# A change to a kernel

A Trainium2 kernel in Tile. Each change is traced through the code before it is run; then its result is given, and at the end why.

## The inputs

From the reference program:

~~~python
D_MODEL = 2048
BATCH = 1
SEQ = 256
DEPTH = 1
GRID_W = 64
EPS = 1e-6
ROPE_THETA = 10000.0
DA_HEADS = 4
DA_HEAD_DIM = 128
DA_WIDTH = DA_HEADS * 2 * DA_HEAD_DIM
Q_BLOCK = 128
NA_HEADS = 8
NA_HEAD_DIM = 128
NA_WIDTH = NA_HEADS * NA_HEAD_DIM
NA_KH_MAX = 8
NA_KW = 16
D_FF = 4 * D_MODEL
N_BRANCHES = 2
IN_SPLITS = [DA_WIDTH, DA_WIDTH, DA_WIDTH, NA_WIDTH, NA_WIDTH, NA_WIDTH, N_BRANCHES * D_MODEL]
IN_COLS = sum(IN_SPLITS)
kernel_name = "hybrid_diffattn_neighattn_gated_encoder"
_drawn_inputs = setup_inputs
def setup_inputs(seed: int = 0) -> dict:
    key = jax.random.key(seed)
    ks = jax.random.split(key, 20)
    f32 = jnp.float32
    def nrm(k, shape, scale):
        return jax.random.normal(k, shape, f32) * scale
    def gain(k, n):
        return 1.0 + 0.05 * jax.random.normal(k, (DEPTH, n), f32)
    return {
        "x": jax.random.normal(ks[0], (BATCH, SEQ, D_MODEL), f32),
        "w_in": nrm(ks[1], (DEPTH, D_MODEL, IN_COLS), D_MODEL ** -0.5),
        "w_branch_a": nrm(ks[2], (DEPTH, DA_WIDTH, D_MODEL), DA_WIDTH ** -0.5),
        "w_branch_b": nrm(ks[3], (DEPTH, NA_WIDTH, D_MODEL), NA_WIDTH ** -0.5),
        "w_out": nrm(ks[4], (DEPTH, D_MODEL, D_MODEL), D_MODEL ** -0.5),
        "norm_mix_pre": gain(ks[5], D_MODEL),
        "norm_mix_post": gain(ks[6], D_MODEL),
        "norm_mlp_pre": gain(ks[7], D_MODEL),
        "norm_mlp_post": gain(ks[8], D_MODEL),
        "lam_q1": nrm(ks[9], (DEPTH, DA_HEAD_DIM), 0.1),
        "lam_k1": nrm(ks[10], (DEPTH, DA_HEAD_DIM), 0.1),
        "lam_q2": nrm(ks[11], (DEPTH, DA_HEAD_DIM), 0.1),
        "lam_k2": nrm(ks[12], (DEPTH, DA_HEAD_DIM), 0.1),
        "subln_w": gain(ks[13], 2 * DA_HEAD_DIM),
        "na_rpb": nrm(ks[14], (DEPTH, NA_HEADS, 2 * NA_KH_MAX - 1, 2 * NA_KW - 1), 0.1),
        "w_up": nrm(ks[15], (DEPTH, D_MODEL, D_FF), D_MODEL ** -0.5),
        "w_down": nrm(ks[16], (DEPTH, D_FF, D_MODEL), D_FF ** -0.5),
    }
def setup_inputs(seed=0):
    import zlib
    import numpy as np
    out = dict(_drawn_inputs(seed))
    spreads = {}
    factors = {'na_rpb': 3.514}
    for name, (base, spread) in spreads.items():
        noise = np.random.default_rng([zlib.crc32(name.encode()), seed]).standard_normal(out[name].shape)
        drawn = base * np.exp(spread * noise) if base else spread * noise
        out[name] = __import__('jax').numpy.asarray(drawn.astype(out[name].dtype))
    for name, factor in factors.items():
        out[name] = (out[name] * factor).astype(out[name].dtype)
    return out
~~~

## The kernel

This version passes the check below.

~~~python
from contextlib import ExitStack, nullcontext
from functools import partial
import numpy as np
import concourse.bass as bass
import concourse.tile as tile
from concourse import mybir
from concourse.masks import make_identity
from concourse._compat import with_exitstack
F32 = mybir.dt.float32
F32R = mybir.dt.float32r
AF = mybir.ActivationFunctionType
ALU = mybir.AluOpType
AX = mybir.AxisListType
P = 128
D = 2048
T = 256
KD = D // P
DFF = 4 * D
HD = 128
EPS = 1e-6
LAMBDA_INIT = 0.8 - 0.6 * float(np.exp(-0.3 * 0))
SCALE = HD**-0.5
GRID_W = 64
NA_KW = 16
NEG = -1e30
NMM = 4
QA, KA, VA, QN, KN, VN, GA, GB = 0, 1024, 2048, 3072, 4096, 5120, 6144, 8192
TC = dict(schedule_with_timeline_sim=True)
@with_exitstack
def encoder_layer(ctx: ExitStack, tc: tile.TileContext, a, out):
    nc = tc.nc
    PSUM = bass.MemoryType.PSUM
    const = ctx.enter_context(tc.tile_pool(name="const", bufs=1))
    pages = ctx.enter_context(tc.tile_pool(name="pages", bufs=27))
    wp = ctx.enter_context(tc.tile_pool(name="wp", bufs=3))
    tmp = ctx.enter_context(tc.tile_pool(name="tmp", bufs=6))
    tiny = ctx.enter_context(tc.tile_pool(name="tiny", bufs=8))
    dram = ctx.enter_context(tc.tile_pool(name="dram", bufs=1, space=bass.MemoryType.DRAM))
    mm = ctx.enter_context(tc.tile_pool(name="mm", bufs=NMM, space=PSUM))
    ms = ctx.enter_context(tc.tile_pool(name="ms", bufs=8 - NMM, space=PSUM))
    def page(shape, dt, name):
        return pages.tile(shape, dt, tag="pg", name=name)
    def t1k(name):
        return tmp.tile([P, T], F32, tag="t1k", name=name)
    def t2k(name, dt=F32):
        return tmp.tile([P, 2, T], dt, tag="t2k", name=name, bufs=7)
    def bank(name, big=False):
        if big:
            return mm.tile([P, 512], F32, tag="mm", name=name)
        return ms.tile([P, 512], F32, tag="ms", name=name)
    def small(w, name):
        return tiny.tile([P, w], F32, tag=f"s{w}", name=name)
    def junk512(n):
        return tmp.tile([P, 2, T], F32, tag="t2k", name=n, bufs=7)
    def along_tokens(r, b, name):
        ps = bank(f"{name}_p")
        for t in range(2):
            dg = t1k(f"{name}_d{t}")
            nc.vector.tensor_scalar_mul(dg[:, :P], ident, r[:, t : t + 1])
            nc.tensor.matmul(ps[:, t * P : (t + 1) * P], ones, dg[:, :P], start=True, stop=True)
        nc.scalar.copy(b, ps[:, :T])
    def inv_rms(ss, n, name, r=None):
        w = ss.shape[1]
        ms_ = small(w, f"{name}_m")
        nc.vector.tensor_scalar(ms_, ss, 1.0 / n, EPS, op0=ALU.mult, op1=ALU.add)
        if r is None:
            r = small(w, f"{name}_r")
        nc.gpsimd.tensor_tensor(r, ms_, expo[:, :w], op=ALU.pow)
        return r
    last_load = [None]
    def load(src, k0, nk, c0, cw, name):
        raw = wp.tile([P, nk, cw], F32, tag="raw", name=f"{name}_w")
        view = src[k0 * P : (k0 + nk) * P, c0 : c0 + cw].rearrange("(k p) c -> p k c", p=P)
        last_load[0] = nc.sync.dma_start(raw, view).ins
        return raw
    def split(raw, name, pieces=2, after=(), then=None):
        _, nk, cw = raw.shape
        hi = wp.tile([P, nk, cw], F32R, tag="hi", name=f"{name}_h")
        lo = wp.tile([P, nk, cw], F32R, tag="lo", name=f"{name}_l")
        for s in range(pieces):
            part = (
                (slice(None), slice(s * nk // pieces, (s + 1) * nk // pieces))
                if nk > 1
                else (slice(None), slice(None), slice(s * cw // pieces, (s + 1) * cw // pieces))
            )
            with ExitStack() as order:
                for ins in after[s] if after else ():
                    order.enter_context(tc.issue_after(ins))
                nc.scalar.copy(hi[part], raw[part])
                nc.vector.tensor_sub(lo[part], raw[part], hi[part].bitcast(F32))
            if then:
                for k in range(s * nk // pieces, (s + 1) * nk // pieces):
                    then(k)
        return hi, lo
    def weight(src, k0, nk, c0, cw, name, after=()):
        return split(load(src, k0, nk, c0, cw, name), name, after=after)
    g_pre = const.tile([P, KD], F32, name="g_pre")
    nc.scalar.dma_start(g_pre, a["g_mix_pre"])
    ident = const.tile([P, P], F32, name="ident")
    make_identity(nc, ident)
    expo = const.tile([P, 4], F32, name="expo")
    nc.gpsimd.memset(expo, -0.5)
    ones = const.tile([P, P], F32, name="ones")
    nc.gpsimd.memset(ones, 1.0)
    xT = [page([P, 4, T], F32, f"xT{i}") for i in range(4)]
    first = [wp.tile([P, 4, 512], F32, tag="raw", name=f"first{i}_w") for i in range(3)]
    fv = [
        a["w_in"][i * 4 * P : (i + 1) * 4 * P, QA : QA + 512].rearrange("(k p) c -> p k c", p=P)
        for i in range(3)
    ]
    for k in range(4):
        nc.sync.dma_start(first[0][:, k], fv[0][:, k])
        nc.sync.dma_start(xT[0][:, k], a["xT"][:, k])
    for i in range(1, 4):
        for h in range(2):
            ks = slice(h * 2, h * 2 + 2)
            if i < 3:
                nc.sync.dma_start(first[i][:, ks], fv[i][:, ks])
            last_load[0] = nc.sync.dma_start(
                xT[i][:, ks], a["xT"][:, i * 4 + h * 2 : i * 4 + h * 2 + 2]
            ).ins
    g_mlp = const.tile([P, KD], F32, name="g_mlp")
    subln = const.tile([P, 2], F32, name="subln")
    cosT = const.tile([P, T], F32, name="cosT")
    sinT = const.tile([P, T], F32, name="sinT")
    lq = t2k("lq").rearrange("p a (b d) -> p (a b) d", d=HD)
    mask = const.tile([P, GRID_W], F32, name="mask")
    def small_inputs():
        nc.sync.dma_start(cosT, a["cosT"])
        nc.sync.dma_start(sinT, a["sinT"])
        for i, n in enumerate(("lam_q1", "lam_k1", "lam_q2", "lam_k2")):
            nc.sync.dma_start(lq[:, i], a[n].partition_broadcast(P))
        nc.sync.dma_start(subln, a["subln"])
        nc.sync.dma_start(mask, a["mask"])
        nc.sync.dma_start(g_mlp, a["g_mlp_pre"])
    pending = []
    chores = []
    pace = [1]
    def advance(n):
        if chores:
            with tc.issue_after(last_load[0]):
                chores.pop(0)()
        for _ in range(n):
            if pending:
                g = pending.pop(0)
                if next(g, None):
                    pending.append(g)
    def wgroup(src, c0, act, nk, evac, name, first=(), hook=None, mid=None, after={}, k_first=False, inner=None):
        ps = [bank(f"{name}_p{b}", True) for b in range(4)]
        def product(b, k, w):
            hi, lo = w
            cs = slice(b * P, (b + 1) * P)
            mv = act(k)
            nc.tensor.matmul(ps[b], hi[:, k % 4, cs], mv, start=(k == 0), stop=False)
            nc.tensor.matmul(
                ps[b][:, :T], lo[:, k % 4, cs], mv[:, :T], start=False, stop=(k == nk - 1)
            )
        for ch in range(nk // 4):
            ks = range(ch * 4, ch * 4 + 4)
            order = hook(ch) if hook else None
            advance(pace[0])
            if ch < len(first):
                w = split(
                    first[ch], f"{name}_{ch}", 4 if ch == 0 else 2, then=lambda k: x_part(ch * 4 + k)
                )
            else:
                w = weight(src, ch * 4, 4, c0, 512, f"{name}_{ch}", [after.get(ch, ())] * 2)
            if k_first and ch == 0:
                last = None
                for k in ks:
                    last = (inner(k) if inner else None) or last
                    with tc.issue_after(last) if last else nullcontext():
                        for b in range(4):
                            product(b, k, w)
            else:
                for b in range(4):
                    for k in ks:
                        product(b, k, w)
                    if ch == nk // 4 - 1:
                        if mid and b == 0:
                            mid()
                        evac(b, ps[b])
    def agroup(src, c0, stat, nk, evac, name, tail=1, between=None):
        ps = [bank(f"{name}_p{t}", True) for t in range(2)]
        def product(t, k, w):
            hi, lo = w
            sh, sl = stat(k, t)
            nc.tensor.matmul(ps[t], sh, hi[:, k % 4], start=(k == 0), stop=False)
            nc.tensor.matmul(ps[t], sh, lo[:, k % 4], start=False, stop=False)
            nc.tensor.matmul(ps[t], sl, hi[:, k % 4], start=False, stop=(k == nk - 1))
        n = nk // 4
        for ch in range(n - tail):
            advance(pace[0])
            w = weight(src, ch * 4, 4, c0, 512, f"{name}_{ch}")
            for t in range(2):
                for k in range(ch * 4, ch * 4 + 4):
                    product(t, k, w)
        advance(pace[0])
        ws = [weight(src, ch * 4, 4, c0, 512, f"{name}_{ch}") for ch in range(n - tail, n)]
        for t in range(2):
            last = None
            for i, k in enumerate(range((n - tail) * 4, nk)):
                if t and between:
                    last = between(i) or last
                with tc.issue_after(last) if last else nullcontext():
                    product(t, k, ws[i // 4])
            evac(t, ps[t])
    def halves(ps, name):
        r = t1k(f"{name}_r")
        nc.scalar.copy(r, ps[:, T:])
        s = t1k(f"{name}_s")
        nc.vector.tensor_add(s, ps[:, :T], r)
        return s
    hT = [page([P, 2, 512], F32R, f"hT{i}") for i in range(8)]
    def x_part(k):
        src = xT[k // 4][:, k % 4]
        d = hT[k // 2][:, k % 2]
        g = g_pre[:, k : k + 1]
        nc.scalar.activation(d[:, :T], src, AF.Copy, scale=g)
        nc.vector.scalar_tensor_tensor(
            d[:, T:], src, g, d[:, :T].bitcast(F32), op0=ALU.mult, op1=ALU.subtract
        )
    hmov = lambda k: hT[k // 2][:, k % 2]
    hstat = lambda k, t: (
        hT[k // 2][:, k % 2, t * P : (t + 1) * P],
        hT[k // 2][:, k % 2, T + t * P : T + (t + 1) * P],
    )
    rx = const.tile([P, 2], F32, name="rx")
    rxb = const.tile([P, T], F32, name="rxb")
    rxs = const.tile([P, 2], F32, name="rxs")
    lam = const.tile([P, 1], F32, name="lam")
    subs = const.tile([P, 2], F32, name="subs")
    bias = []
    NR = 7
    W = 2 * GRID_W - 1
    skew = dram.tile([8 * NR, GRID_W, W], F32, name="skew")
    ssx = const.tile([P, 8], F32, name="ssx")
    xp = []
    def x_rows(i):
        xt = page([P, 2, 512], F32, f"x_{i}")
        nc.sync.dma_start(
            xt, a["x"].rearrange("(t p) c -> p t c", p=P)[:, :, i * 512 : (i + 1) * 512]
        )
        xp.append(xt)
    def x_squares(i):
        for t in range(2):
            j = junk512("jx0").rearrange("p a b -> p (a b)")
            nc.scalar.activation(
                j, xp[i][:, t], AF.Square, accum_out=ssx[:, t * 4 + i : t * 4 + i + 1]
            )
    def row_scales():
        sx = small(2, "sx")
        nc.vector.tensor_reduce(sx, ssx.rearrange("p (t h) -> p t h", h=4), axis=AX.X, op=ALU.add)
        inv_rms(sx, D, "rx", rx)
        along_tokens(rx, rxb, "rxb")
        nc.vector.tensor_scalar_mul(rxs, rx, SCALE)
        nc.vector.tensor_mul(cosT, cosT, rxb)
        nc.vector.tensor_mul(sinT, sinT, rxb)
    def head_constants():
        lv = t2k("lv")
        lpv = lv[:, 0].rearrange("p (c d) -> p c d", c=2)
        nc.vector.tensor_mul(lpv, lq[:, 0::2], lq[:, 1::2])
        ls = small(2, "ls")
        nc.vector.tensor_reduce(ls, lpv, axis=AX.X, op=ALU.add)
        le = small(2, "le")
        nc.scalar.activation(le, ls, AF.Exp)
        nc.vector.scalar_tensor_tensor(
            lam, le[:, 0:1], LAMBDA_INIT, le[:, 1:2], op0=ALU.add, op1=ALU.subtract
        )
        nc.vector.tensor_scalar_mul(subs, subln, 1.0 - LAMBDA_INIT)
    def skew_write(h):
        nc.sync.dma_start(
            skew[h * NR : (h + 1) * NR].rearrange("r c j -> c r j"),
            a["rpbp"][h].partition_broadcast(GRID_W),
        )
    def position_bias(j):
        bt = page([P, 2, 6, GRID_W], F32, f"bias{j}")
        for hh in range(2):
            h = j * 2 + hh
            for rr in range(2):
                v = skew[h * NR : (h + 1) * NR]
                o = v.offset + (1 - rr) * GRID_W * W + GRID_W - 1
                src = bass.AP(v.tensor, o, [[W - 1, GRID_W], [GRID_W * W, 6], [1, GRID_W]])
                nc.sync.dma_start(bt[rr * 64 : (rr + 1) * 64, hh], src)
            nc.vector.tensor_add(
                bt[:, hh], bt[:, hh], mask.unsqueeze(1).to_broadcast([P, 6, GRID_W])
            )
        bias.append(bt)
    def prelude(ch):
        if ch == 2:
            with tc.issue_after(last_load[0]):
                small_inputs()
                x_rows(0)
        if ch == 3:
            with tc.issue_after(last_load[0]):
                x_rows(1)
            for k in range(12, 16):
                x_part(k)
    def second(ch):
        if ch == 0:
            with tc.issue_after(last_load[0]):
                x_rows(2)
                x_rows(3)
        if ch < 2:
            x_squares(2 * ch)
            x_squares(2 * ch + 1)
        if ch == 2:
            row_scales()
        if ch == 3:
            head_constants()
    oT = {}
    def parts(dst, at, src):
        hi, lo = dst
        nc.scalar.copy(hi[at], src)
        nc.vector.tensor_sub(lo[at], src, hi[at].bitcast(F32))
    def product3(ps, stat, s_at, mov, m_at, start, stop):
        for i, (sp, mp) in enumerate(((0, 0), (0, 1), (1, 0))):
            nc.tensor.matmul(
                ps, stat[sp][s_at], mov[mp][m_at], start=start and i == 0, stop=stop and i == 2
            )
    def rope_evac(dst):
        def evac(b, ps):
            s = halves(ps, "rope")
            u = t1k("rope_u")
            nc.vector.tensor_mul(u[0:64], s[64:128], sinT[64:128])
            nc.vector.tensor_mul(u[64:128], s[0:64], sinT[0:64])
            nc.vector.tensor_mul(s, s, cosT)
            nc.vector.tensor_add(s, s, u)
            parts(dst, (slice(None), b), s)
        return evac
    def plain_evac(dst):
        def evac(b, ps):
            parts(dst, (slice(None), b), halves(ps, "pl"))
        return evac
    def scaled_evac(dst):
        def evac(b, ps):
            s = halves(ps, "sc")
            nc.vector.tensor_mul(s, s, rxb)
            parts(dst, (slice(None), b), s)
        return evac
    def v_evac(dst):
        hi, lo = dst
        def evac(t, ps):
            r = rx[:, t : t + 1]
            nc.scalar.activation(hi[:, t], ps, AF.Copy, scale=r)
            nc.vector.scalar_tensor_tensor(
                lo[:, t], ps, r, hi[:, t].bitcast(F32), op0=ALU.mult, op1=ALU.subtract
            )
        return evac
    def p_transposed(p, name):
        pt = bank(f"{name}_pt")
        for kt in range(2):
            for t in range(2):
                nc.tensor.transpose(
                    pt[:, kt * T + t * P : kt * T + (t + 1) * P],
                    p[:, t, kt * P : (kt + 1) * P],
                    ident,
                )
        r = [t2k(f"{name}_pT{i}", F32R) for i in range(2)]
        parts(r, slice(None), pt.rearrange("p (k q) -> p k q", k=2))
        return r
    def diff_head(h, qT, kT, v, hl, sc):
        p = t2k(f"dp{h}")
        for t in range(2):
            s = bank(f"ds{h}{t}")
            for c in range(2):
                product3(
                    s[:, c * T : (c + 1) * T],
                    qT,
                    (slice(None), hl * 2 + c, slice(t * P, (t + 1) * P)),
                    kT,
                    (slice(None), hl * 2 + c),
                    True,
                    True,
                )
            nb = small(2, f"dnb{h}{t}")
            nc.vector.tensor_reduce(
                nb, s.rearrange("p (c k) -> p c k", c=2), axis=AX.X, op=ALU.max, negate=True
            )
            nbs = small(2, f"dnbs{h}{t}")
            nc.vector.tensor_scalar_mul(nbs, nb, sc[t])
            e = t2k(f"de{h}{t}")
            z = small(2, f"dz{h}{t}")
            for c in range(2):
                nc.scalar.activation(
                    e[:, c],
                    s[:, c * T : (c + 1) * T],
                    AF.Exp,
                    bias=nbs[:, c : c + 1],
                    scale=sc[t],
                    accum_out=z[:, c : c + 1],
                )
            rz = small(2, f"drz{h}{t}")
            nc.vector.reciprocal(rz, z)
            nc.vector.tensor_mul(rz[:, 1:2], rz[:, 1:2], lam)
            nc.vector.tensor_scalar_mul(e[:, 1], e[:, 1], rz[:, 1:2])
            nc.vector.scalar_tensor_tensor(
                p[:, t], e[:, 0], rz[:, 0:1], e[:, 1], op0=ALU.mult, op1=ALU.subtract
            )
        yield True
        pT = p_transposed(p, f"d{h}")
        yield True
        o = bank(f"do{h}")
        for t in range(2):
            for kt in range(2):
                product3(
                    o[:, t * T : (t + 1) * T],
                    pT,
                    (slice(None), kt, slice(t * P, (t + 1) * P)),
                    v,
                    (slice(None), kt, slice(hl * T, (hl + 1) * T)),
                    kt == 0,
                    kt == 1,
                )
        ss = small(2, f"dss{h}")
        on = t2k(f"don{h}")
        for t in range(2):
            nc.scalar.activation(
                on[:, t], o[:, t * T : (t + 1) * T], AF.Square, accum_out=ss[:, t : t + 1]
            )
        r = inv_rms(ss, 2 * HD, f"dr{h}")
        for t in range(2):
            nc.vector.tensor_scalar_mul(on[:, t], o[:, t * T : (t + 1) * T], r[:, t : t + 1])
        yield True
        pt = bank(f"dot{h}")
        for eb in range(2):
            for t in range(2):
                nc.tensor.transpose(
                    pt[:, eb * T + t * P : eb * T + (t + 1) * P],
                    on[:, t, eb * P : (eb + 1) * P],
                    ident,
                )
        ot = page([P, 2, 512], F32R, f"oaT{h}")
        for eb in range(2):
            src = pt[:, eb * T : (eb + 1) * T]
            g = subs[:, eb : eb + 1]
            nc.scalar.activation(ot[:, eb, :T], src, AF.Copy, scale=g)
            nc.vector.scalar_tensor_tensor(
                ot[:, eb, T:], src, g, ot[:, eb, :T].bitcast(F32), op0=ALU.mult, op1=ALU.subtract
            )
            oT["a", h * 2 + eb] = ot[:, eb]
    def na_head(h, qT, kT, v, hl):
        p = t2k(f"np{h}")
        s = bank(f"ns{h}")
        for t in range(2):
            product3(
                s[:, t * T : (t + 1) * T],
                qT,
                (slice(None), hl, slice(t * P, (t + 1) * P)),
                kT,
                (slice(None), hl),
                True,
                True,
            )
        b = bias[h // 2][:, h % 2]
        for t in range(2):
            nc.vector.scalar_tensor_tensor(
                p[:, t],
                s[:, t * T : (t + 1) * T],
                rxs[:, t : t + 1],
                b[:, 2 - 2 * t : 6 - 2 * t].rearrange("p i c -> p (i c)"),
                op0=ALU.mult,
                op1=ALU.add,
            )
        nb = small(2, f"nnb{h}")
        nc.vector.tensor_reduce(nb, p, axis=AX.X, op=ALU.max, negate=True)
        z = small(2, f"nz{h}")
        for t in range(2):
            nc.scalar.activation(
                p[:, t], p[:, t], AF.Exp, bias=nb[:, t : t + 1], accum_out=z[:, t : t + 1]
            )
        rz = small(2, f"nrz{h}")
        nc.vector.reciprocal(rz, z)
        for t in range(2):
            nc.vector.tensor_scalar_mul(p[:, t], p[:, t], rz[:, t : t + 1])
        yield True
        pT = p_transposed(p, f"n{h}")
        yield True
        o = bank(f"no{h}")
        for kt in range(2):
            product3(
                o[:, :T],
                v,
                (slice(None), kt, slice(hl * P, (hl + 1) * P)),
                pT,
                (slice(None), kt),
                kt == 0,
                kt == 1,
            )
        if h % 2 == 0:
            oT["nt", h // 2] = page([P, 2, 512], F32R, f"onT{h}")
        ot = oT["nt", h // 2][:, h % 2]
        nc.scalar.copy(ot[:, :T], o[:, :T])
        nc.vector.tensor_sub(ot[:, T:], o[:, :T], ot[:, :T].bitcast(F32))
        oT["n", h] = ot
    w_in = a["w_in"]
    head = dict(first=first, hook=prelude, k_first=True)
    head_k = dict(hook=second)
    for kind in ("a", "n"):
        for half in range(2):
            qc, kc, vc = (QA, KA, VA) if kind == "a" else (QN, KN, VN)
            off = half * 512
            nm = f"{kind}{half}"
            qT, kT = [[page([P, 4, T], F32R, f"{c}{nm}{i}") for i in range(2)] for c in "qk"]
            v = [page([P, 2, 512], F32R, f"v{nm}{i}") for i in range(2)]
            qev, kev = (rope_evac, rope_evac) if kind == "a" else (plain_evac, scaled_evac)
            wgroup(w_in, qc + off, hmov, KD, qev(qT), f"q{nm}", **(head if nm == "a0" else {}))
            wgroup(w_in, kc + off, hmov, KD, kev(kT), f"k{nm}", **(head_k if nm == "a0" else {}))
            agroup(w_in, vc + off, hstat, KD, v_evac(v), f"v{nm}")
            if kind == "a":
                sc = [rxs[:, t : t + 1] for t in range(2)] if half == 0 else [SCALE] * 2
                pending += [diff_head(half * 2 + hl, qT, kT, v, hl, sc) for hl in range(2)]
            else:
                pending += [na_head(half * 4 + hl, qT, kT, v, hl) for hl in range(4)]
            if nm == "a0":
                chores += [partial(skew_write, h) for h in range(8)]
            elif nm == "a1":
                chores += [partial(position_bias, j) for j in range(2)]
            elif nm == "n0":
                chores += [lambda: None] * 10 + [partial(position_bias, j) for j in range(2, 4)]
    pace[0] = 2
    mT = []
    for cg in range(4):
        gate = []
        for br, gc in (("a", GA), ("b", GB)):
            g = page([P, 4, T], F32, f"g{br}{cg}")
            def gate_evac(b, ps, g=g):
                s = halves(ps, "gate")
                nc.vector.tensor_mul(s, s, rxb)
                nc.scalar.activation(g[:, b], s, AF.Sigmoid)
            wgroup(w_in, gc + cg * 512, hmov, KD, gate_evac, f"g{br}{cg}")
            gate.append(g)
        advance(99)
        for g, br, src, o in ((gate[0], "a", a["w_branch_a"], "a"), (gate[1], "b", a["w_branch_b"], "n")):
            def br_evac(b, ps, g=g):
                s = halves(ps, "br")
                nc.vector.tensor_mul(g[:, b], g[:, b], s)
            wgroup(src, cg * 512, lambda k, o=o: oT[o, k], 8, br_evac, f"b{br}{cg}")
        mh = page([P, 4, T], F32R, f"mh{cg}")
        ml = page([P, 4, T], F32R, f"ml{cg}")
        nc.vector.tensor_add(gate[0], gate[0], gate[1])
        nc.scalar.copy(mh, gate[0])
        nc.vector.tensor_sub(ml, gate[0], mh.bitcast(F32))
        mT.append((mh, ml))
    def mstat(k, t):
        mh, ml = mT[k // 4]
        return mh[:, k % 4, t * P : (t + 1) * P], ml[:, k % 4, t * P : (t + 1) * P]
    gpost = [page([P, 1024], F32, f"gpost{h}") for h in range(2)]
    for h in range(2):
        nc.sync.dma_start(
            gpost[h], a["g_mix_post"][:, h * 1024 : (h + 1) * 1024].partition_broadcast(P)
        )
    x2 = [page([P, 1024], F32, f"x2_{i}") for i in range(4)]
    for t in range(2):
        for h in range(2):
            nc.sync.dma_start(
                x2[t * 2 + h], a["x"][t * P : (t + 1) * P, h * 1024 : (h + 1) * 1024]
            )
    yw = [page([P, 1024], F32, f"yw{i}") for i in range(4)]
    ssy = [small(4, f"ssy{t}") for t in range(2)]
    ss2 = [small(4, f"ss2{t}") for t in range(2)]
    ry = const.tile([P, 2], F32, name="ry")
    r2 = const.tile([P, 2], F32, name="r2")
    r2b = const.tile([P, T], F32, name="r2b")
    hT2 = [page([P, 2, 512], F32R, f"h2T{i}") for i in range(8)]
    def post_norm(t):
        sy = small(1, f"sy{t}")
        nc.vector.tensor_reduce(sy, ssy[t], axis=AX.X, op=ALU.add)
        inv_rms(sy, D, f"ry{t}", ry[:, t : t + 1])
    def residual_parts(t, c, after=None):
        cs = slice((c % 2) * 512, (c % 2 + 1) * 512)
        xt = x2[t * 2 + c // 2][:, cs]
        with tc.issue_after(after) if after else nullcontext():
            nc.vector.scalar_tensor_tensor(
                xt, yw[t * 2 + c // 2][:, cs], ry[:, t : t + 1], xt, op0=ALU.mult, op1=ALU.add
            )
        for h in range(2):
            pt = bank(f"h2T_t{t}{c}{h}")
            for i in range(2):
                kk = h * 2 + i
                last = nc.tensor.transpose(
                    pt[:, i * P : (i + 1) * P], xt[:, kk * P : (kk + 1) * P], ident
                )
            for i in range(2):
                k = c * 4 + h * 2 + i
                d = hT2[k // 2][:, k % 2]
                src = pt[:, i * P : (i + 1) * P]
                hi = d[:, t * P : (t + 1) * P]
                g = g_mlp[:, k : k + 1]
                act = nc.scalar.activation(hi, src, AF.Copy, scale=g)
                vec = nc.vector.scalar_tensor_tensor(
                    d[:, T + t * P : T + (t + 1) * P],
                    src,
                    g,
                    hi.bitcast(F32),
                    op0=ALU.mult,
                    op1=ALU.subtract,
                )
        return last.ins, act.ins, vec.ins
    def between(i):
        return residual_parts(0, i - 5)[0] if i in (5, 6) else None
    def mlp_squares(t):
        for c in range(4):
            cs = slice((c % 2) * 512, (c % 2 + 1) * 512)
            j = junk512("jx").rearrange("p a b -> p (a b)")
            nc.scalar.activation(
                j, x2[t * 2 + c // 2][:, cs], AF.Square, accum_out=ss2[t][:, c : c + 1]
            )
    def mlp_scale(t):
        s2 = small(1, f"s2{t}")
        nc.vector.tensor_reduce(s2, ss2[t], axis=AX.X, op=ALU.add)
        inv_rms(s2, D, f"r2{t}", r2[:, t : t + 1])
    for cg in range(4):
        def y_evac(t, ps, cg=cg):
            j = junk512("jy").rearrange("p a b -> p (a b)")
            nc.scalar.activation(j, ps, AF.Square, accum_out=ssy[t][:, cg : cg + 1])
            cs = slice((cg % 2) * 512, (cg % 2 + 1) * 512)
            nc.vector.tensor_mul(yw[t * 2 + cg // 2][:, cs], ps, gpost[cg // 2][:, cs])
            if cg == 3:
                post_norm(t)
        agroup(
            a["w_out"], cg * 512, mstat, KD, y_evac, f"y{cg}", *((2, between) if cg == 3 else ())
        )
    mlp_squares(0)
    tail = [residual_parts(1, 0)]
    after = {1: tail[0][1:]}
    def first_up_inner(k):
        if k == 1:
            tail.append(residual_parts(1, 1, tail[0][2]))
            after[2] = tail[-1][1:]
            return tail[-1][0]
    def first_up_chunk(ch):
        if 1 <= ch <= 2:
            residual_parts(0, ch + 1)
            tail.append(residual_parts(1, ch + 1, tail[-1][2]))
        if ch == 2:
            with tc.issue_after(tail[-1][1]):
                mlp_squares(1)
            for t in range(2):
                mlp_scale(t)
    first_up = dict(
        after=after,
        hook=first_up_chunk,
        inner=first_up_inner,
        mid=partial(along_tokens, r2, r2b, "r2b"),
        k_first=True,
    )
    ust = {}
    def usplit(i):
        uh = page([P, 4, T], F32R, f"uh{i}")
        ul = page([P, 4, T], F32R, f"ul{i}")
        nc.scalar.copy(uh, uT[i])
        nc.vector.tensor_sub(ul, uT[i], uh.bitcast(F32))
        ust[i] = (uh, ul)
    def dweight(k):
        if k % 4 == 0 and k // 4 not in ust:
            usplit(k // 4)
        return weight(a["w_down"], k, 1, 0, D, f"d{k}")
    uT = []
    for cg in range(DFF // 512):
        u = page([P, 4, T], F32, f"u{cg}")
        def u_evac(b, ps, u=u):
            s = halves(ps, "up")
            nc.vector.scalar_tensor_tensor(s, s, 0.0, r2b, op0=ALU.max, op1=ALU.mult)
            nc.scalar.activation(u[:, b], s, AF.Square)
        wgroup(a["w_up"], cg * 512, lambda k: hT2[k // 2][:, k % 2], KD, u_evac, f"u{cg}", **({} if cg else first_up))
        uT.append(u)
        if cg == DFF // 512 - 2:
            usplit(0)
    acc = [[bank(f"acc{t}{c}", t * 4 + c >= 8 - NMM) for c in range(4)] for t in range(2)]
    NK = DFF // P
    LAST = 3
    def dmm(k, t, c, w):
        uh, ul = ust[k // 4]
        ts_ = slice(t * P, (t + 1) * P)
        cs = slice(c * 512, (c + 1) * 512)
        hi, lo = w
        nc.tensor.matmul(acc[t][c], uh[:, k % 4, ts_], hi[:, 0, cs], start=(k == 0), stop=False)
        nc.tensor.matmul(acc[t][c], uh[:, k % 4, ts_], lo[:, 0, cs], start=False, stop=False)
        nc.tensor.matmul(
            acc[t][c], ul[:, k % 4, ts_], hi[:, 0, cs], start=False, stop=(k == NK - 1)
        )
    ws = [dweight(k) for k in range(2)]
    for t in range(2):
        for k in range(2):
            for c in range(4):
                dmm(k, t, c, ws[k])
    for k in range(2, NK - LAST):
        w = dweight(k)
        for t in range(2):
            for c in range(4):
                dmm(k, t, c, w)
    gp2 = [page([P, 1024], F32, f"gp2{h}") for h in range(2)]
    for h in range(2):
        nc.sync.dma_start(
            gp2[h], a["g_mlp_post"][:, h * 1024 : (h + 1) * 1024].partition_broadcast(P)
        )
    ws = [dweight(k) for k in range(NK - LAST, NK)]
    for t in range(2):
        ssd = small(4, f"ssd{t}")
        zw = [page([P, 1024], F32, f"zw{t}{h}") for h in range(2)]
        for c in range(4):
            for i in range(LAST):
                dmm(NK - LAST + i, t, c, ws[i])
            j = junk512("jd").rearrange("p a b -> p (a b)")
            nc.scalar.activation(j, acc[t][c], AF.Square, accum_out=ssd[:, c : c + 1])
            cs = slice((c % 2) * 512, (c % 2 + 1) * 512)
            nc.vector.tensor_mul(zw[c // 2][:, cs], acc[t][c], gp2[c // 2][:, cs])
        sd = small(1, f"sd{t}")
        nc.vector.tensor_reduce(sd, ssd, axis=AX.X, op=ALU.add)
        rd = inv_rms(sd, D, f"rd{t}")
        for c in range(4):
            cs = slice((c % 2) * 512, (c % 2 + 1) * 512)
            z = zw[c // 2][:, cs]
            nc.vector.scalar_tensor_tensor(
                z, z, rd, x2[t * 2 + c // 2][:, cs], op0=ALU.mult, op1=ALU.add
            )
            nc.sync.dma_start(out[t * P : (t + 1) * P, c * 512 : (c + 1) * 512], z)
def _host_arrays(inputs):
    f = {k: np.ascontiguousarray(v) for k, v in inputs.items()}
    arr = {
        "x": f["x"][0],
        "xT": f["x"][0].T.reshape(KD, P, T).transpose(1, 0, 2),
        "w_in": f["w_in"][0],
        "w_branch_a": f["w_branch_a"][0],
        "w_branch_b": f["w_branch_b"][0],
        "w_out": f["w_out"][0],
        "w_up": f["w_up"][0],
        "w_down": f["w_down"][0],
        "g_mix_pre": f["norm_mix_pre"][0].reshape(KD, P).T,
        "g_mlp_pre": f["norm_mlp_pre"][0].reshape(KD, P).T,
        "g_mix_post": f["norm_mix_post"],
        "g_mlp_post": f["norm_mlp_post"],
        "subln": f["subln_w"][0].reshape(2, P).T,
        "lam_q1": f["lam_q1"],
        "lam_k1": f["lam_k1"],
        "lam_q2": f["lam_q2"],
        "lam_k2": f["lam_k2"],
        "rpbp": np.pad(f["na_rpb"][0][:, 4:11], ((0, 0), (0, 0), (48, 48))),
    }
    inv = np.float32(1.0) / (
        np.float32(10000.0) ** (np.arange(0, HD, 2, dtype=np.float32) / np.float32(HD))
    )
    ang = np.arange(T, dtype=np.float32)[:, None] * inv[None, :].astype(np.float32)
    cos, sin = np.cos(ang).T, np.sin(ang).T
    arr["cosT"] = np.concatenate([cos, cos]).astype(np.float32)
    arr["sinT"] = np.concatenate([sin, -sin]).astype(np.float32)
    col = np.arange(GRID_W)
    start = np.clip(col - NA_KW // 2, 0, GRID_W - NA_KW)[:, None]
    m = np.where((col >= start) & (col < start + NA_KW), 0.0, NEG).astype(np.float32)
    arr["mask"] = np.concatenate([m, m])
    return {k: np.ascontiguousarray(v) for k, v in arr.items()}
def kernel(**inputs):
    import concourse.bacc as _bacc
    from concourse.bass_utils import run_bass_kernel_spmd as _run
    arrays = {f"in_{k}": v for k, v in _host_arrays(inputs).items()}
    nc = _bacc.Bacc("TRN2", target_bir_lowering=False, num_devices=1)
    aps = {
        k[3:]: nc.dram_tensor(k, v.shape, mybir.dt.from_np(v.dtype), kind="ExternalInput").ap()
        for k, v in arrays.items()
    }
    o = nc.dram_tensor("out_y", (T, D), F32, kind="ExternalOutput").ap()
    with tile.TileContext(nc, **TC) as tc:
        encoder_layer(tc, aps, o)
    r = _run(nc, [arrays], core_ids=[0])
    return r.results[0]["out_y"].reshape(1, T, D)
~~~

## The check

Each version is built for the chip and then run in the instruction-level simulator with its race detector on. The run must end, and the outputs must be finite and agree with the reference within bounds. A version can fail by a data race, a semaphore race, a deadlock, NaN or inf, wrong values, a read of memory that it has not written, or a refusal by the build. The simulator fills memory that was never written with NaN and refuses most reads of bytes that still belong to an earlier tile. Tile gives a tile its slot at its first write; tiles of one tag take their slots in the order in which the code first writes them, while other ready work may be reordered; a deadlock over slots is found when the kernel is built.

## Change 1, to the kernel above

~~~diff
--- before.py
+++ after.py
@@ -68,6 +68,7 @@
         nc.gpsimd.tensor_tensor(r, ms_, expo[:, :w], op=ALU.pow)
         return r
     last_load = [None]
+    front = []
     def load(src, k0, nk, c0, cw, name):
         raw = wp.tile([P, nk, cw], F32, tag="raw", name=f"{name}_w")
         view = src[k0 * P : (k0 + nk) * P, c0 : c0 + cw].rearrange("(k p) c -> p k c", p=P)
@@ -77,6 +78,7 @@
         _, nk, cw = raw.shape
         hi = wp.tile([P, nk, cw], F32R, tag="hi", name=f"{name}_h")
         lo = wp.tile([P, nk, cw], F32R, tag="lo", name=f"{name}_l")
+        prev = front if then else ()
         for s in range(pieces):
             part = (
                 (slice(None), slice(s * nk // pieces, (s + 1) * nk // pieces))
@@ -84,13 +86,13 @@
                 else (slice(None), slice(None), slice(s * cw // pieces, (s + 1) * cw // pieces))
             )
             with ExitStack() as order:
-                for ins in after[s] if after else ():
+                for ins in (*(after[s] if after else ()), *prev):
                     order.enter_context(tc.issue_after(ins))
                 nc.scalar.copy(hi[part], raw[part])
                 nc.vector.tensor_sub(lo[part], raw[part], hi[part].bitcast(F32))
-            if then:
-                for k in range(s * nk // pieces, (s + 1) * nk // pieces):
-                    then(k)
+                if then:
+                    for k in range(s * nk // pieces, (s + 1) * nk // pieces):
+                        front[:] = then(k)
         return hi, lo
     def weight(src, k0, nk, c0, cw, name, after=()):
         return split(load(src, k0, nk, c0, cw, name), name, after=after)
@@ -216,10 +218,11 @@
         src = xT[k // 4][:, k % 4]
         d = hT[k // 2][:, k % 2]
         g = g_pre[:, k : k + 1]
-        nc.scalar.activation(d[:, :T], src, AF.Copy, scale=g)
-        nc.vector.scalar_tensor_tensor(
+        i = nc.scalar.activation(d[:, :T], src, AF.Copy, scale=g).ins
+        j = nc.vector.scalar_tensor_tensor(
             d[:, T:], src, g, d[:, :T].bitcast(F32), op0=ALU.mult, op1=ALU.subtract
-        )
+        ).ins
+        return i, j
     hmov = lambda k: hT[k // 2][:, k % 2]
     hstat = lambda k, t: (
         hT[k // 2][:, k % 2, t * P : (t + 1) * P],
@@ -287,26 +290,22 @@
             )
         bias.append(bt)
     def prelude(ch):
-        if ch == 2:
-            with tc.issue_after(last_load[0]):
-                small_inputs()
-                x_rows(0)
         if ch == 3:
-            with tc.issue_after(last_load[0]):
-                x_rows(1)
             for k in range(12, 16):
                 x_part(k)
+    def tables():
+        with tc.issue_after(last_load[0]):
+            small_inputs()
     def second(ch):
-        if ch == 0:
-            with tc.issue_after(last_load[0]):
-                x_rows(2)
-                x_rows(3)
-        if ch < 2:
-            x_squares(2 * ch)
-            x_squares(2 * ch + 1)
-        if ch == 2:
+        with tc.issue_after(last_load[0]):
+            if ch < 2:
+                x_rows(2 * ch)
+                x_rows(2 * ch + 1)
+        if ch in (1, 2):
+            x_squares(2 * ch - 2)
+            x_squares(2 * ch - 1)
+        if ch == 3:
             row_scales()
-        if ch == 3:
             head_constants()
     oT = {}
     def parts(dst, at, src):
@@ -494,7 +493,7 @@
         nc.vector.tensor_sub(ot[:, T:], o[:, :T], ot[:, :T].bitcast(F32))
         oT["n", h] = ot
     w_in = a["w_in"]
-    head = dict(first=first, hook=prelude, k_first=True)
+    head = dict(first=first, hook=prelude, mid=tables, k_first=True)
     head_k = dict(hook=second)
     for kind in ("a", "n"):
         for half in range(2):
~~~

### Trace

1. The diff, hunk by hunk.
 - `front = []`: a Python list of instructions; no memory touched.
 - `split`: `prev = front if then else ()`; the `issue_after` set gains `*prev`; the `then(k)` loop moves inside the `with`, and its result goes to `front[:]`. This touches the order of copies and subtractions into tags `hi` and `lo`, and of `x_part` into hT pages.
 - `x_part`: same two instructions and operands, now returning their `.ins`.
 - `prelude`: loses `small_inputs()`, `x_rows(0)` and `x_rows(1)`; keeps `x_part(12..15)`. New `tables()` issues `small_inputs()` (cosT, sinT, lq in tag `t2k`, subln, mask, g_mlp).
 - `second`: row loads at ch 0 and 1, squares at ch 1 and 2, `row_scales` and `head_constants` at ch 3. Touches pages `x_0..3`, `ssx`, tag `t2k`.
 - `head` gains `mid=tables`.

2. Does `split` still run as Python, with the right lists? `front` is defined before `split` in the same function and is only mutated by slice, so no rebinding problem arises. `then` is `lambda k: x_part(ch * 4 + k)`, which now returns `(i, j)`, so `front[:] = then(k)` stores two instructions. `prev` is the same list object as `front`, and `*prev` is unpacked afresh for each s.
 - First trip (ch 0, s 0): `prev` is empty, `after` is `()`, so no edges. The copy and subtraction of k=0 run, then x_part(0), and `front` = its pair.
 - ch 0, s 1: edges to x_part(0)'s ScalarE and VectorE instructions.
 - ch 1, s 0: pieces=2, edges to x_part(3); k 0 and 1 are split, then x_part(4), x_part(5).
 - Last, ch 2, s 1: edges to x_part(9); then x_part(10), x_part(11).
 For ordinary weights `then` is None, `prev` is `()`, and `after[s]` is indexed as earlier on a two-element list. The lists close.

3. Can the new edges make a cycle? Each edge runs from a later-traced instruction to an earlier one on the same engine. A cycle would need an earlier instruction to depend on a later one. x_part(k) depends on `xT`, `g_pre` and its own hT page; it reads nothing of `hi` or `lo`. The copy of piece s depends on `first[ch]`, loaded by DMAs that wait on no compute. Slots: `hi` has 3 buffers, and ch 0, 1 and 2 take exactly three, so none of these copies waits on a matmul. hT takes 8 pages and xT 4, out of 27. The new edges therefore all point backwards in program order on both engines.
 The edges are NoSync, so they give no completion order. Data order does not rest on them: the subtraction's read of `hi`, and the second x_part instruction's read of `d[:, :T]`, are tracked reads of tiles whose semaphores Tile generates.

4. Who writes cosT and sinT before q's first rope evacuation? In `wgroup`, q of a0 has nk=16, hence four chunks. Chunk 0 takes the `k_first` branch, which never calls `mid`; chunks 1 to 3 take the else branch. At ch 3, b 0: products for k 12..15, then `if mid and b == 0: mid()`, then `evac(b, ps[b])`. So `small_inputs()` is traced before the first `nc.vector.tensor_mul(u[0:64], s[64:128], sinT[64:128])`. The read-after-write is seen and waited on. `head` is passed only when `nm == "a0"`, so the tables are loaded once.

5. Other readers of the moved tables: `lq` and `subln` are read in `head_constants` (k group, ch 3); `mask` in `position_bias` (a chore queued at a1); `g_mlp` in `residual_parts`. All are traced after q's ch 3. No reader is left ahead of its DMA.

6. Is `last_load[0]` sensible in `tables`? At ch 3, `ch < len(first)` is 3 < 3, false, so `weight` calls `load`, which sets it to q's fourth load, on SP. The DMAs of `small_inputs` are also on SP and are traced later, so these edges go backwards. In `second(0)` it is the same load; in `second(1)` it is k's ch 0 load. At ch 2 and 3 the `with` body traces nothing, which is harmless.

7. Could the SP queue now block itself? q's evacuation needs cosT, which sits behind q's fourth load. That load needs a `raw` slot, released by the split of `first[0]`, which needs DMAs, free `hi`/`lo` slots and, through the new edges, x_part(0) to x_part(2) with their hT pages. Suppose instead k's loads run ahead of the tables: they need `raw` slots, their splits need `hi` slots, and from the split of k's last chunk on these are freed by k's matmuls, which need the four `mm` banks held by q until evacuation. For a cycle, a load whose slot is still held would have to precede the tables in the queue. The scheduler allocates slots from the free pool, and the table DMAs are ready earlier: const tiles and an unused `t2k` slot, with no wait on compute beyond that of q's fourth load. Such a blocked load cannot take its slot before the releasing work is scheduled, and that work needs the tables scheduled. This closes as no cycle.

8. Tag `t2k`, 7 buffers. First writes in code order: lq (in `tables`), then four `jx0` at k ch 1, four at ch 2, then lv at ch 3. lq lives until `head_constants`, holding one slot; each `jx0` is a write-only target released at once. Six slots serve eight `jx0` tiles in turn, then lv. No starvation.

9. Pages. xT 4, hT 8, then qT 2 (evacuations), x_0..3, kT 2, v 2: 22 in all even with no release, below 27. qT's first write now comes ahead of `x_0`, and that evacuation does not need x rows, so the changed order adds no circular wait.

10. Do x_squares and row_scales see all their inputs?
 - second(0): x_rows(0), x_rows(1), so `xp` has length 2.
 - second(1): x_rows(2), x_rows(3), then squares 0 and 1.
 - second(2): squares 2 and 3. Columns `t * 4 + i` for t 0..1 and i 0..3 make all eight of `ssx`.
 - second(3): `row_scales` reduces `ssx`, writes rx, rxb and rxs, and multiplies cosT and sinT by rxb; `head_constants` follows.
 Every column is written before the reduction.

11. Is the rotation scaled the right number of times? q of a0 evacuates with unscaled cosT, traced before `row_scales`, and `sc` uses `rxs` for half 0. k of a0 evacuates at ch 3; the hook runs at the top of that chunk, ahead of its products and evacuations, so k gets the scaled tables. The in-place `nc.vector.tensor_mul(cosT, cosT, rxb)` follows q's reads as a tracked write-after-read. v's `rx` and the heads' `lam`, `subs` and `rxs` come later still. Values are unchanged.

12. PSUM and small tiles: `along_tokens` takes an `ms` bank apart from k's four `mm` banks, so its `start=True` does not clear bits in k's open groups. The Trainium skill's PSUM page confines a first_mm clear to the output's own bank. Its `t1k` tiles (6 buffers) precede k's rope tiles in code order and depend only on ident and rx.

13. Weighing: no fault was found. The riskiest moved access is the rope evacuation's read of cosT and sinT, now loaded only in the last chunk of q; `if mid and b == 0` ahead of `evac(b, ps[b])` closes it. Residual risk lies in the scheduler's slot order around the late tables. The forecast is that the version passes.

Verdict before the run: it passes the check (chance of passing: 94 in 100).

### Result

The version passed the check.

## Why change 1 passed

A near version read memory that it had not written, or went out of bounds:

~~~text
RuntimeError: Attempt to read data for sbuf tensor sinT_117 (id: 20) accessed memory that's uninitialized
~~~

From that version to this one:

~~~diff
--- before.py
+++ after.py
@@ -69,4 +69,5 @@
         return r
     last_load = [None]
+    front = []
     def load(src, k0, nk, c0, cw, name):
         raw = wp.tile([P, nk, cw], F32, tag="raw", name=f"{name}_w")
@@ -78,5 +79,5 @@
         hi = wp.tile([P, nk, cw], F32R, tag="hi", name=f"{name}_h")
         lo = wp.tile([P, nk, cw], F32R, tag="lo", name=f"{name}_l")
-        prev = ()
+        prev = front if then else ()
         for s in range(pieces):
             part = (
@@ -92,5 +93,5 @@
                 if then:
                     for k in range(s * nk // pieces, (s + 1) * nk // pieces):
-                        prev = then(k)
+                        front[:] = then(k)
         return hi, lo
     def weight(src, k0, nk, c0, cw, name, after=()):
@@ -293,8 +294,9 @@
             for k in range(12, 16):
                 x_part(k)
+    def tables():
+        with tc.issue_after(last_load[0]):
+            small_inputs()
     def second(ch):
         with tc.issue_after(last_load[0]):
-            if ch == 0:
-                small_inputs()
             if ch < 2:
                 x_rows(2 * ch)
@@ -492,5 +494,5 @@
         oT["n", h] = ot
     w_in = a["w_in"]
-    head = dict(first=first, hook=prelude, k_first=True)
+    head = dict(first=first, hook=prelude, mid=tables, k_first=True)
     head_k = dict(hook=second)
     for kind in ("a", "n"):
~~~

The place most easily broken is the first rope evacuation of q in `a0`. It reads `sinT[64:128]`, then `sinT[0:64]` and `cosT`, and this change removes the table loads from `prelude`.

What keeps it right is `mid=tables` in `head`, with `if mid and b == 0:` standing before `evac(b, ps[b])`. Chunk 0 takes the `k_first` branch; in the fourth chunk `small_inputs()` is traced ahead of the first evacuation, so Tile sees a write before the read and makes the read wait.

The near version's `head` passed no `mid`. It called `small_inputs()` in `second` at `if ch == 0:`, a hook of the k group, traced after all four of q's evacuations. A read traced with no earlier writer has nothing to wait for. The message names `sinT`, which is the first table that `rope_evac` reads.

The rule, that the load must be traced before its reader, comes from the code and the message together. The edits around `front` and `prev` alter only issue order and touch no byte of `sinT`.

The later scaling also holds: `row_scales` at k's `ch == 3` runs after q's reads and before k's evacuations, with all eight columns of `ssx` filled at `ch` 1 and 2.

The trace in hindsight. The forecast was right. Step 4 decided it: it placed `mid()` before `evac(b, ps[b])` in q's last chunk, the very order that the near version lacked. The recounts agree: 22 pages against 27, eight `jx0` tiles on the six slots left beside `lq`, eight `ssx` columns, and edges to x_part(0), x_part(3) and x_part(9).

Step 7 rested partly on a guess about the scheduler, "the table DMAs are ready earlier". The build and run settle that doubt for this version: no slot deadlock arose with the later tables. They settle nothing about the chip.

To carry over. When loads of shared tables move to a later hook or group, find the first evacuation that reads each table and check that the load is still traced before it. Here a `mid` call just ahead of `evac` passed, and a hook of the next group did not.
